# A change to a kernel

A Trainium2 kernel in raw Bass. Each change is traced through the code before it is run; then its result is given, and at the end why.

## The inputs

From the reference program:

~~~python
D_MODEL = 1024
BATCH = 1
SEQ = 512
DEPTH = 2
DEC_BATCH = 8
DEC_SEQ = 1
PAST_LEN = 512
PAGE_SIZE = 128
DEPTH_A = DEPTH // 2
DEPTH_B = DEPTH - DEPTH_A
A_HEAD = 64
A_HEADS = D_MODEL // A_HEAD
LORA_DECAY = 64
LORA_AAA = 64
LORA_MV = 32
LORA_GATE = 160
LNX_EPS = 64e-5
WINDOWS = (128, 512, 2048)
DILATIONS = (1, 4, 16)
N_GROUPS_B = len(WINDOWS)
B_HEAD = 64
B_HEADS_PER_GROUP = D_MODEL // B_HEAD
B_KV_HEADS = 4
B_REP = B_HEADS_PER_GROUP // B_KV_HEADS
QBLOCK = 128
N_BUCKETS = 32
MAX_DISTANCE = 2048
MOE_GROUPS = 4
MOE_EXPERTS_PER_GROUP = 4
MOE_EXPERTS = MOE_GROUPS * MOE_EXPERTS_PER_GROUP
MOE_TOP_K = 2
MOE_HIDDEN = 512
ALPHA = (2.0 * DEPTH) ** 0.25
BETA = (8.0 * DEPTH) ** -0.25
LN_EPS = 1e-5
kernel_name = 'yoco_rwkv7_dilated_hmoe_step'
~~~

The reference program's inputs, by name, type and shape:

~~~text
x_prompt: float32 [1, 512, 1024]
x_sample: float32 [8, 1, 1024]
state_a_wkv: float32 [1, 8, 16, 64, 64]
state_a_shift: float32 [1, 8, 1024]
cache_kv_g0: float32 [8, 128, 2, 4, 64]
cache_kv_g1: float32 [8, 512, 2, 4, 64]
cache_kv_g2: float32 [8, 512, 2, 4, 64]
ln_g: float32 [2, 2, 1024]
ln_b: float32 [2, 2, 1024]
a_mu: float32 [1, 6, 1024]
a_w_rkv: float32 [1, 3, 1024, 1024]
a_w0: float32 [1, 1024]
a_w1: float32 [1, 1024, 64]
a_w2: float32 [1, 64, 1024]
a_a0: float32 [1, 1024]
a_a1: float32 [1, 1024, 64]
a_a2: float32 [1, 64, 1024]
a_v0: float32 [0, 1024]
a_v1: float32 [0, 1024, 32]
a_v2: float32 [0, 32, 1024]
a_g1: float32 [1, 1024, 160]
a_g2: float32 [1, 160, 1024]
a_k_k: float32 [1, 1024]
a_k_a: float32 [1, 1024]
a_r_k: float32 [1, 16, 64]
a_lnx_g: float32 [1, 1024]
a_lnx_b: float32 [1, 1024]
a_w_o: float32 [1, 1024, 1024]
b_w_kv: float32 [1024, 3, 2, 4, 64]
b_w_q: float32 [1, 1024, 3072]
b_w_o: float32 [1, 1024, 1024]
rel_bias: float32 [32, 48]
moe_w_gc: float32 [2, 1024, 4]
moe_b_gc: float32 [2, 4]
moe_w_gf: float32 [2, 1024, 4, 4]
moe_b_gf: float32 [2, 4, 4]
moe_w_gate: float32 [2, 16, 1024, 512]
moe_w_up: float32 [2, 16, 1024, 512]
moe_w_down: float32 [2, 16, 512, 1024]
~~~

## The kernel

This version passes the check below. Parts that the changes do not touch are left out, as marked.

~~~python
import math
from contextlib import ExitStack
import numpy as np
import concourse.bass as bass
from concourse import mybir
F32 = mybir.dt.float32
I32 = mybir.dt.int32
U32 = mybir.dt.uint32
ACT = mybir.ActivationFunctionType
ALU = mybir.AluOpType
AX = mybir.AxisListType.X
D = 1024
# ... lines 13 to 16 left out
KT = D // 128
# ... lines 18 to 36 left out
CAP = 96
SUBS = CAP // 32
# ... lines 39 to 86 left out
def constants():
# ... lines 88 to 90 left out
    c.add("ident", np.eye(128, dtype=np.float32))
# ... lines 92 to 119 left out
class Core:
# ... lines 121 to 157 left out
    def c(self, name, rows=128):
        at, n = self.layout.at[name]
        return self.const[0:rows, at:at + n]
# ... lines 161 to 177 left out
    def take_chunk(self, pe):
        i = self.used
        pe.wait_ge(self.landed[self.slot_of[i]], self.lands_at[i])
        self.used += 1
        return self.slots[self.slot_of[i]]
# ... lines 183 to 188 left out
        self.core, self.chunks = core, chunks
    def upto(self, sp, used_here, stop, pool=range(RING)):
        core = self.core
# ... lines 192 to 194 left out
def to_feature_major(core, rows, feats, feed=None, wait=None):
    nc, ps = core.nc, core.banks
    turned, copied = core.sem("turned"), core.sem("turn_copied")
    core.used_at_block = core.used
    with nc.Block() as block:
# ... lines 200 to 204 left out
        def _(pe):
            for b in range(2 * TILES):
# ... lines 207 to 210 left out
                for q in range(4):
                    kt = 4 * half + q
                    ins = pe.transpose(ps[b % 8][:, q * 128:q * 128 + n], rows[0:n, tile, kt * 128:(kt + 1) * 128],
                                       core.c("ident")[0:n, 0:n])
# ... lines 215 to 223 left out
def time_mix_projections(core, vecs, out, kk, feed, low_dram):
    nc, ps, io = core.nc, core.banks, core.io
    with ExitStack() as own:
# ... lines 227 to 243 left out
        S = core.sem
# ... lines 245 to 255 left out
        core.used_at_block = core.used
        with nc.Block() as block:
# ... lines 258 to 293 left out
            def _(pe):
                ident = core.c("ident")
                pe.wait_ge(ident_in, 16)
                for t in range(TILES):
# ... lines 298 to 302 left out
                    for kt in range(KT):
                        bank = ps[2 * (t % 4) + kt // 4]
                        ins = pe.transpose(bank[:, (kt % 4) * 128:(kt % 4) * 128 + n], xrows[t][:, kt * 128:(kt + 1) * 128], ident[0:n, 0:n])
# ... lines 306 to 308 left out
                pe.transpose(ps[2][:, 0:104], vrows, ident[0:104, 0:104]).then_inc(vec_turned, 1)
                pe.wait_ge(shift_in, 16)
                pe.wait_ge(kept_hi, 2)
                for kt in range(KT):
                    ins = pe.transpose(ps[3][:, kt * 8:kt * 8 + 8], shrows[:, kt * 128:(kt + 1) * 128], ident[0:REQ, 0:REQ])
# ... lines 314 to 333 left out
                w = as_k(256)(core.take_chunk(pe))
# ... lines 335 to 343 left out
                for c in range(1, 4):
                    w = as_k(256)(core.take_chunk(pe))
# ... lines 346 to 370 left out
                for mt in range(KT):
                    job = WAK + 3 * mt
                    if mt % 2 == 0:
                        w = as_k(256)(core.take_chunk(pe))
# ... lines 375 to 387 left out
                for mt in range(KT):
                    if mt % 2 == 0:
                        w = as_k(256)(core.take_chunk(pe))
# ... lines 391 to 470 left out
            def _(act):
# ... lines 472 to 501 left out
                evacuate(GATE, low_ga, ACT.Sigmoid)
                evacuate(GATE + 1, low_gb, ACT.Sigmoid, rows=slice(0, 32))
# ... lines 504 to 506 left out
                for mt in range(KT):
                    job = WAK + 3 * mt
                    evacuate(job, out["w"][:, mt], ACT.Sigmoid, bias=vecs[:, 48 + mt:49 + mt])
                    evacuate(job + 1, out["a"][:, mt], ACT.Sigmoid, bias=vecs[:, 56 + mt:57 + mt])
# ... lines 511 to 526 left out
def time_mix_chunks(core, f, kk):
    nc, ps, io = core.nc, core.banks, core.io
    QUADS = PAIRS // 2
    with ExitStack() as own:
# ... lines 531 to 566 left out
        S = core.sem
# ... lines 568 to 580 left out
        ident = core.c("ident")
# ... lines 582 to 592 left out
        with nc.Block() as block:
# ... lines 594 to 616 left out
            def _(pe):
                def warm(n):
                    for i in range(n):
                        pe.matmul(ps[i % 2][:, :], ident, core.const[:, 0:512], start=True, stop=True)
# ... lines 621 to 635 left out
                def turn_t(k, l):
# ... lines 637 to 644 left out
                    for q in range(QUADS):
                        ins = pe.transpose(ps[2][:, 128 * q:128 * q + 128], Tt[k % 2][:, q], ident)
# ... lines 647 to 676 left out
                def turn_v_b(c):
                    pe.wait_ge(ks_copied, 2 * c + 2)
                    for q in range(QUADS):
                        ins = pe.transpose(ps[3][:, 128 * q:128 * q + 128], VS[c % 2][:, 2 * q:2 * q + 2], ident)
                    ins.then_inc(v_ready, 1)
                    for q in range(QUADS):
                        ins = pe.transpose(ps[4][:, 128 * q:128 * q + 128], B[c % 2][:, 2 * q:2 * q + 2], ident)
                    ins.then_inc(bt_ready, 1)
                def turn_k(c):
                    pe.wait_ge(v_copied, c + 1)
                    for q in range(QUADS):
                        ins = pe.transpose(ps[3][:, 128 * q:128 * q + 128], K[c % 2][:, 2 * q:2 * q + 2], ident)
                    ins.then_inc(kt_ready, 1)
                def turn_vector(n):
                    if n:
                        pe.wait_ge(vec_copied, 2 * n)
                    for kt in range(KT):
                        ins = pe.transpose(ps[5 + kt // 4][0:REQ, (kt % 4) * 128:(kt % 4 + 1) * 128], names[n][1][:, kt, SEQ:ROWS], ident)
# ... lines 695 to 713 left out
                def turn_w(c):
# ... lines 715 to 717 left out
                    for q in range(QUADS):
                        ins = pe.transpose(ps[7][:, 128 * q:128 * q + 128], WT[:, 2 * q:2 * q + 2], ident)
# ... lines 720 to 1000 left out
        with nc.Block() as block:
            @block.tensor
            def _(pe):
                for p in range(PAIRS):
                    ins = pe.transpose(ps[p // 4][0:64, (p % 4) * 128:(p % 4) * 128 + 128], M[:, p], core.c("ident"))
                ins.then_inc(done, 1)
                pe.wait_ge(back, 16)
                for kt in range(KT):
                    ins = pe.transpose(ps[2][:, kt * 8:kt * 8 + 8], yrows[:, kt * 128:(kt + 1) * 128], ident[0:REQ, 0:REQ])
# ... lines 1010 to 1026 left out
    nc, ps, io = core.nc, core.banks, core.io
# ... lines 1028 to 1032 left out
        S = core.sem
# ... lines 1034 to 1039 left out
        core.used_at_block = core.used
# ... lines 1041 to 1161 left out
def output_rows(core, z, rows, feed, stop):
    nc, ps = core.nc, core.banks
    mm, ev = core.sem("out_product"), core.sem("out_added")
    req, req_added = core.sem("request_product"), core.sem("request_added")
    core.used_at_block = core.used
    with nc.Block() as block:
# ... lines 1168 to 1171 left out
        def _(pe):
            job = 0
            for q in range(4):
                w = as_k(256)(core.take_chunk(pe))
# ... lines 1176 to 1201 left out
def norm_rows(core, rows, layer, which, stores, combine=None, final_rows=None, then=None):
# ... lines 1203 to 1216 left out
        core.used_at_block = core.used
# ... lines 1218 to 1309 left out
def gate_up(slot, i, q):
    return slot.rearrange("p (m k n) -> p m k n", m=2, k=2)[:, :, i, 128 * q:128 * q + 128]
def expert_layer(core, rows, x, layer, plan, feed, stop):
    nc, ps, io = core.nc, core.banks, core.io
    with ExitStack() as own:
        extra = core.sb(own, "ring_extra", [128, EXTRA, SLOT])
        core.slots = core.slots[0:RING] + [extra[:, i] for i in range(EXTRA)]
# ... lines 1317 to 1328 left out
        xT = core.sb(own, "xT", [128, KT, CAP])
        sg = core.sb(own, "sg", [128, SUBS, 128])
        hid = core.sb(own, "hid", [128, SUBS, 128])
        hT = core.sb(own, "hT", [128, SUBS, 128])
        lgT = xT[:, :, :].rearrange("p k t -> p (k t)")
        over = hid[:, :, :].rearrange("p u k -> p (u k)")[:, 0:112].rearrange("p (e k) -> p e k", e=16)
        ge = hT[:, :, :].rearrange("p u k -> p (u k)")[:, 0:16 * SPILLS].rearrange("p (w e) -> p w e", e=16)
        yo = [core.sb(own, f"yo{i}", [128, SUBS, 256]) for i in range(2)]
# ... lines 1337 to 1342 left out
        gu, sd, gd, hd = core.sem("gate_up"), core.sem("sigmoid"), core.sem("gated"), core.sem("hidden")
        ht, hc = core.sem("hidden_turned"), core.sem("hidden_copied")
        yd, yc, ys = core.sem("down"), core.sem("down_copied"), [core.sem(f"down_stored{i}") for i in range(2)]
        v = {n: core.sem("spill_" + n) for n in ("x_turned", "x_copied", "gate_up", "sigmoid", "gated", "hidden",
                                                 "turned", "h_copied", "down", "y_copied", "stored", "slot_free", "x_landed", "passed")}
        v_landed = [core.sem(f"spill_weights_landed{j}") for j in range(2)]
        core.used_at_block = core.used
        steps = {}
        turned_in = (2, 7)
# ... lines 1352 to 1354 left out
        with nc.Block() as block:
            @block.vector
            def _(dve):
# ... lines 1358 to 1362 left out
                    dve.wait_ge(d, count["n"])
                def by_tile(a):
                    return a.rearrange("p (o e) -> p o e", o=1).to_broadcast([128, TILES, a.shape[1]])
                step(dve.memset(L[:, 4, :], 0.0))
                step(dve.memset(at[:, 0, :], 0.0))
                for b in range(0, 2 * TILES, 2):
                    tile, n = b // 2, tile_rows(b // 2)
                    dve.wait_ge(turned, b + 1)
                    src = ps[b % 8][:, :].rearrange("p (q t) -> p q t", q=4)[:, :, 0:n]
                    dve.tensor_copy(x[:, 0:4, tile * 128:tile * 128 + n], src).then_inc(copied, 1)
                dve.wait_ge(lg, 1)
                dve.tensor_copy(lgT[:, 0:HALF], ps[0][:, 0:HALF]).then_inc(lgc, 1)
                dve.wait_ge(lt, 1)
                step(dve.tensor_reduce(L[:, 0:4, :], ps[2][:, :].rearrange("p (t g c) -> p t c g", t=4, g=4)[:, :, 0:20, :], AX, ALU.add))
                dve.wait_ge(lt, 2)
                step(dve.tensor_reduce(L[0:REQ, 4, :], ps[3][0:REQ, 0:128].rearrange("p (g c) -> p c g", g=4)[:, 0:20, :], AX, ALU.add))
                dve.wait_ge(core.router_landed, 16 * 8)
                step(dve.tensor_tensor(L[:, :, :], L[:, :, :], by_tile(br), ALU.add))
                Lg = L[:, :, 0:4]
                rank4 = by_tile(core.c("rank16")[:, 0:4])
                rank16 = by_tile(core.c("rank16"))
                step(dve.tensor_reduce(s[:, :, 0:1], Lg, AX, ALU.max))
                step(dve.tensor_tensor(g[:, :, :, 1], Lg, s[:, :, 0:1].to_broadcast([128, TILES, 4]), ALU.subtract), "group_logits")
                step(dve.scalar_tensor_tensor(g[:, :, :, 0], g[:, :, :, 1], 0.0, rank4, ALU.is_ge, ALU.mult))
                step(dve.tensor_reduce(s[:, :, 1:2], g[:, :, :, 0], AX, ALU.max))
                step(dve.tensor_tensor(g[:, :, :, 0], g[:, :, :, 0], s[:, :, 1:2].to_broadcast([128, TILES, 4]), ALU.is_lt))
                other = g[:, :, :, 0:1].to_broadcast([128, TILES, 4, 4])
                step(dve.scalar_tensor_tensor(le[:, 0].rearrange("p t (g e) -> p t g e", g=4), other, NEG,
                                              L[:, :, 4:20].rearrange("p t (g e) -> p t g e", g=4), ALU.mult, ALU.add))
                for k in range(2):
                    m = s[:, :, 2 + k:3 + k]
                    step(dve.tensor_reduce(m, le[:, 0], AX, ALU.max))
                    step(dve.tensor_tensor(o[:, k], le[:, 0], m.to_broadcast([128, TILES, 16]), ALU.is_equal))
                    step(dve.tensor_tensor(o[:, k], o[:, k], rank16, ALU.mult))
                    step(dve.tensor_reduce(s[:, :, 4:5], o[:, k], AX, ALU.max))
                    step(dve.tensor_tensor(o[:, k], o[:, k], s[:, :, 4:5].to_broadcast([128, TILES, 16]), ALU.is_equal))
                    if k == 0:
                        step(dve.scalar_tensor_tensor(le[:, 0], o[:, 0], 3.0 * NEG, le[:, 0], ALU.mult, ALU.add))
                step(dve.tensor_tensor(s[:, :, 5:6], s[:, :, 3:4], s[:, :, 2:3], ALU.subtract), "pair_logit")
                for k in range(2):
                    step(dve.tensor_tensor(o[:, k], o[:, k], core.c("valid").rearrange("p (t o) -> p t o", o=1).to_broadcast([128, TILES, 16]), ALU.mult))
                step(dve.tensor_tensor(o[:, 2], o[:, 0], o[:, 1], ALU.add), "selected")
                dve.wait_ge(ex, 2)
                step(dve.tensor_reduce(s[:, :, 6:7], g[:, :, :, 2], AX, ALU.add))
                step(dve.scalar_tensor_tensor(s[:, :, 6:7], s[:, :, 7:8], 1.0, s[:, :, 6:7], ALU.add, ALU.mult))
                step(dve.reciprocal(plan["weights"][:, 0, :].rearrange("p (t o) -> p t o", o=1), s[:, :, 6:7]))
                step(dve.tensor_tensor(plan["weights"][:, 1, :].rearrange("p (t o) -> p t o", o=1),
                                       plan["weights"][:, 0, :].rearrange("p (t o) -> p t o", o=1), s[:, :, 7:8], ALU.mult))
                dve.wait_ge(rk, 2)
                total = ps[5][:, 0:80].rearrange("p (t e) -> p t e", t=TILES)
                for t in range(TILES - 1):
                    step(dve.tensor_tensor(at[:, t + 1, :], total[:, t, :], at[:, t, :], ALU.add))
                step(dve.tensor_tensor(cnt[:, 0], total[:, 4, :], at[:, 4, :], ALU.add))
                step(dve.tensor_tensor(le[:, 0], ps[4][:, 0:80].rearrange("p (t e) -> p t e", t=TILES), at[:, :, :], ALU.add))
                step(dve.tensor_tensor(le[:, 0], le[:, 0], by_tile(core.c("place")), ALU.add))
                step(dve.tensor_tensor(over[:, :, :], cnt[:, 0].rearrange("p (e o) -> p e o", o=1).to_broadcast([128, 16, 7]),
                                       core.c("steps").rearrange("p (o k) -> p o k", o=1).to_broadcast([128, 16, 7]), ALU.is_gt))
                step(dve.tensor_reduce(cnt[:, 1], over[:, :, :], AX, ALU.add))
                step(dve.tensor_tensor_scan(cnt[:, 2], core.c("ones")[:, 0:16], cnt[:, 1], 0.0, ALU.mult, ALU.add))
                step(dve.tensor_tensor(cnt[:, 3], cnt[:, 2], cnt[:, 1], ALU.subtract))
                step(dve.scalar_tensor_tensor(cnt[:, 3], cnt[:, 3], float(SPILL), core.c("spilled"), ALU.mult, ALU.add))
                step(dve.tensor_tensor(le[:, 1], le[:, 0], by_tile(core.c("full")), ALU.is_ge))
                step(dve.tensor_tensor(le[:, 1], le[:, 1], by_tile(cnt[:, 3]), ALU.mult))
                step(dve.tensor_tensor(le[:, 0], le[:, 0], le[:, 1], ALU.add))
                for k in range(2):
                    step(dve.tensor_tensor(le[:, 1], le[:, 0], o[:, k], ALU.mult))
                    step(dve.tensor_reduce(sf[:, k], le[:, 1], AX, ALU.add))
                    step(dve.tensor_copy(plan["slots"][:, k, :], sf[:, k, :]), f"slots{k}")
                step(dve.tensor_tensor(ge[:, :, :], core.c("spillno").rearrange("p (w e) -> p w e", e=16),
                                       cnt[:, 2:3, :].to_broadcast([128, SPILLS, 16]), ALU.is_ge))
                step(dve.tensor_reduce(ef[:, :], ge[:, :, :], AX, ALU.add))
                step(dve.tensor_scalar(ef[:, :], ef[:, :], 15.0, None, ALU.min))
                step(dve.tensor_copy(plan["expert"][:, :], ef[:, :]))
                step(dve.tensor_copy(plan["spills"][:, :], cnt[:, 2, 15:16]), "plan")
                def take(e):
                    if e:
                        dve.wait_ge(gu, SUBS * e)
                    for h in range(2):
                        dve.wait_ge(xt, 2 * e + h + 1)
                        dve.tensor_copy(xT[:, 4 * h:4 * h + 4, :], ps[5 + h][:, :].rearrange("p (q t) -> p q t", q=4)[:, :, 0:CAP]).then_inc(xc, 1)
# ... lines 1443 to 1456 stand in the diff
                        dve.wait_ge(v["x_turned"], i + 2)
                        for h in range(2):
                            ins = dve.tensor_copy(xT[:, 4 * h:4 * h + 4, 0:SPILL], ps[5 + h][:, :].rearrange("p (q t) -> p q t", q=4)[:, :, 0:SPILL])
                            ins.then_inc(v["x_copied"], 1)
                        for u in range(2):
                            dve.wait_ge(v["sigmoid"], 2 * i + u + 1)
                            dve.tensor_tensor(sg[:, u], sg[:, u], ps[u][:, 0:128], ALU.mult).then_inc(v["gated"], 1)
                            dve.wait_ge(v["gated"], 2 * i + u + 1)
                            dve.tensor_tensor(hid[:, u], sg[:, u], ps[u][:, 128:256], ALU.mult).then_inc(v["hidden"], 1)
                        for u in range(2):
                            dve.wait_ge(v["turned"], 2 * i + u + 1)
                            dve.tensor_copy(hT[:, u], ps[turned_in[u]][:, 0:128]).then_inc(v["h_copied"], 1)
                take(0)
                for e in range(EXPERTS):
                    gated(e, 0)
                    gated(e, 1)
                    if e + 1 < EXPERTS:
                        take(e + 1)
                    gated(e, 2)
                    for u in range(SUBS):
                        take_hidden(e, u)
            @block.sync
            def _(sp):
                feed.upto(sp, 0, stop, every)
                gate = io["moe_w_gate"][layer].rearrange("e (k p) n -> e p k n", p=128)
                up = io["moe_w_up"][layer].rearrange("e (k p) n -> e p k n", p=128)
                down = io["moe_w_down"][layer].rearrange("e (k p) n -> e p k n", p=128)
                half = lambda slot, m: slot[:, 1024 * m:1024 * m + 1024].rearrange("p (k n) -> p k n", k=2)
                sp.wait_ge(d, steps["plan"])
                n = spills(sp)
                with sp.Fori(0, SPILLS) as i:
                    with sp.If(i < n):
                        e = sp.value_load(plan["expert"][0:1, bass.ds(i, 1)], min_val=0, max_val=EXPERTS - 1)
                        pick = lambda w: w[bass.ds(e, 1)].rearrange("o p k n -> (o p) k n")
                        for j in range(4):
                            sp.wait_ge(v["slot_free"], 6 * i + j + 1)
                            sp.dma_start(half(v_ring[j % 2], 0), pick(gate)[:, 2 * j:2 * j + 2]).then_inc(v_landed[j % 2], 16)
                            sp.dma_start(half(v_ring[j % 2], 1), pick(up)[:, 2 * j:2 * j + 2]).then_inc(v_landed[j % 2], 16)
                            if j == 0:
                                sp.wait_ge(scat, 16 * 2 * TILES)
                                sp.wait_ge(v["x_turned"], i + 1)
                                sp.dma_start(v_x[:, :], core.expert_in[bass.ds(SPILL_AT + SPILL * i, 128), :]).then_inc(v["x_landed"], 16)
                        for j in range(2):
                            sp.wait_ge(v["slot_free"], 6 * i + 4 + j + 1)
                            sp.dma_start(v_ring[j].rearrange("p (k n) -> p k n", k=2), pick(down)[:, 2 * j:2 * j + 2]).then_inc(v_landed[j], 16)
                feed.upto(sp, 6 * EXPERTS, stop, every)
            @block.scalar
            def _(act):
                for b in range(1, 2 * TILES, 2):
                    tile, n = b // 2, tile_rows(b // 2)
                    act.wait_ge(turned, b + 1)
                    src = ps[b % 8][:, :].rearrange("p (q t) -> p q t", q=4)[:, :, 0:n]
                    act.activation(x[:, 4:8, tile * 128:tile * 128 + n], src, ACT.Copy).then_inc(copied, 1)
                act.wait_ge(lg, 2)
                act.activation(lgT[:, HALF:ROWS], ps[1][:, 0:HALF], ACT.Copy).then_inc(lgc, 1)
                act.wait_ge(d, steps["group_logits"])
                act.activation(g[:, :, :, 2], g[:, :, :, 1], ACT.Exp).then_inc(ex, 1)
                act.wait_ge(d, steps["pair_logit"])
                act.activation(s[:, :, 7:8], s[:, :, 5:6], ACT.Exp).then_inc(ex, 1)
                act.sem_inc(v["y_copied"], 2)
                act.sem_inc(v["stored"], 64)
                act.wait_ge(d, steps["plan"])
                n = spills(act)
                with act.Fori(0, SPILLS) as i:
                    with act.If(i < n):
                        for u in range(2):
                            act.wait_ge(v["gate_up"], 2 * i + u + 1)
                            act.activation(sg[:, u], ps[u][:, 0:128], ACT.Sigmoid).then_inc(v["sigmoid"], 1)
                        act.wait_ge(v["stored"], 64 * i + 64)
                        for u in range(2):
                            act.wait_ge(v["down"], 2 * i + u + 1)
                            act.activation(v_y[:, u], ps[3 + u][:, 0:256], ACT.Copy).then_inc(v["y_copied"], 1)
                        act.wait_ge(v["y_copied"], 2 * i + 4)
                        dst = out_rows(SPILL_AT + SPILL * i, 2)
                        for r in range(4):
                            act.dma_start(dst[r], v_y[32 * r:32 * r + 32, :, :]).then_inc(v["stored"], 16)
                def sigmoid(e):
                    for u in range(SUBS):
                        i = SUBS * e + u
# ... lines 1536 to 1542 stand in the diff
                    for u in range(SUBS):
                        i = SUBS * e + u
                        act.wait_ge(yd, i + 1)
                        act.activation(yo[e % 2][:, u], ps[3 + i % 2][:, 0:256], ACT.Copy).then_inc(yc, 1)
                    act.wait_ge(yc, SUBS * e + SUBS)
                    dst = out_rows(CAP * e, SUBS)
                    for r in range(4):
                        act.dma_start(dst[r], yo[e % 2][32 * r:32 * r + 32, :, :]).then_inc(ys[e % 2], 16)
                for e in range(EXPERTS + 1):
                    if e < EXPERTS:
                        sigmoid(e)
                    if e:
                        results(e - 1)
                for b in range(2):
                    act.wait_ge(ys[b], 64 * (EXPERTS // 2))
                act.wait_ge(v["stored"], 64 * n + 64)
                act.sem_inc(v["passed"], 1)
            @block.tensor
            def _(pe):
                for b in range(2 * TILES):
                    tile, half = divmod(b, 2)
                    n = tile_rows(tile)
                    if b >= 8:
                        pe.wait_ge(copied, b)
                    for q in range(4):
                        kt = 4 * half + q
                        ins = pe.transpose(ps[b % 8][:, q * 128:q * 128 + n], rows[0:n, tile, kt * 128:(kt + 1) * 128],
                                           core.c("ident")[0:n, 0:n])
                    ins.then_inc(turned, 1)
                pe.wait_ge(copied, 2 * TILES)
                pe.wait_ge(core.router_landed, 16 * 8)
                for h in range(2):
                    for j in range(2):
                        for q in range(4):
                            ins = pe.matmul(ps[h][32 * q:32 * q + 32, 0:HALF], wr[:, 2 * q + j, :], x[:, 2 * q + j, h * HALF:(h + 1) * HALF],
                                            start=j == 0, stop=j == 1)
                    ins.then_inc(lg, 1)
                pe.wait_ge(lgc, 2)
                for t in range(TILES):
                    n = tile_rows(t)
                    ins = pe.transpose(ps[2 + t // 4][0:n, (t % 4) * 128:(t % 4) * 128 + 128], lgT[:, t * 128:t * 128 + n], core.c("ident"))
                    if t >= 3:
                        ins.then_inc(lt, 1)
                pe.wait_ge(d, steps["selected"])
                chosen = o[:, 2].rearrange("p t e -> p (t e)")
                pe.matmul(ps[4][:, 0:80], core.c("earlier"), chosen, start=True, stop=True).then_inc(rk, 1)
                pe.matmul(ps[5][:, 0:80], core.c("ones"), chosen, start=True, stop=True).then_inc(rk, 1)
                def turn_x(e):
                    pe.wait_ge(xl[e % 2], 16 * (e // 2) + 16)
                    for h in range(2):
                        for q in range(4):
                            kt = 4 * h + q
                            ins = pe.transpose(ps[5 + h][:, q * 128:q * 128 + CAP], xe[e % 2][0:CAP, kt * 128:(kt + 1) * 128], core.c("ident")[0:CAP, 0:CAP])
# ... lines 1596 to 1605 stand in the diff
                n = spills(pe)
                with pe.Fori(0, SPILLS) as i:
                    with pe.If(i < n):
                        pe.wait_ge(v["x_landed"], 16 * i + 16)
                        for kt in range(KT):
                            ins = pe.transpose(ps[5 + kt // 4][:, kt % 4 * 128:kt % 4 * 128 + 128], v_x[:, kt * 128:(kt + 1) * 128], core.c("ident"))
                        ins.then_inc(v["x_turned"], 1)
                        pe.wait_ge(v["x_copied"], 2 * i + 2)
                        for j in range(4):
                            pe.wait_ge(v_landed[j % 2], 80 * i + 32 * (j // 2) + 32)
                            for u in range(2):
                                for kt in (2 * j, 2 * j + 1):
                                    for q in range(4):
                                        ins = pe.matmul(ps[u][32 * q:32 * q + 32, 0:256], xT[:, kt, 32 * u:32 * u + 32], gate_up(v_ring[j % 2], kt % 2, q),
                                                        start=kt == 0, stop=kt == KT - 1)
                                if j == 3:
                                    ins.then_inc(v["gate_up"], 1)
                            pe.drain().then_inc(v["slot_free"], 1)
                        for u in range(2):
                            pe.wait_ge(v["hidden"], 2 * i + u + 1)
                            pe.transpose(ps[turned_in[u]][:, 0:128], hid[:, u], core.c("ident")).then_inc(v["turned"], 1)
                        pe.wait_ge(v["h_copied"], 2 * i + 2)
                        pe.wait_ge(v["y_copied"], 2 * i + 2)
                        for j in range(2):
                            pe.wait_ge(v_landed[j], 80 * i + 80)
                            for u in range(2):
                                for k in (2 * j, 2 * j + 1):
                                    for r in range(4):
                                        ins = pe.matmul(ps[3 + u][32 * r:32 * r + 32, 0:256], hT[:, u, 32 * k:32 * k + 32],
                                                        v_ring[j].rearrange("p (k n) -> p k n", k=2)[:, k % 2, 256 * r:256 * r + 256],
                                                        start=k == 0, stop=k == 3)
                                if j == 1:
                                    ins.then_inc(v["down"], 1)
                            pe.drain().then_inc(v["slot_free"], 1)
# ... lines 1640 to 1657 stand in the diff
                        i = SUBS * e + u
                        pe.wait_ge(hc, i + 1)
                        if i >= 2:
                            pe.wait_ge(yc, i - 1)
                        for k in range(4):
                            for r in range(4):
                                ins = pe.matmul(ps[3 + i % 2][32 * r:32 * r + 32, 0:256], hT[:, u, 32 * k:32 * k + 32],
                                                w[k // 2][:, k % 2, 256 * r:256 * r + 256], start=k == 0, stop=k == 3)
                            if u == SUBS - 1 and k == 1:
                                ins.then_inc(core.slot_free, 1)
                        ins.then_inc(yd, 1)
                turn_x(0)
                for e in range(EXPERTS + 1):
                    if e < EXPERTS:
                        gate_and_up(e)
                        if e + 1 < EXPERTS:
                            turn_x(e + 1)
                        pe.drain().then_inc(core.slot_free, 1)
                    if e:
                        down(e - 1)
                    if e < EXPERTS:
                        for u in range(SUBS):
                            turn_hidden(e, u)
                    if e:
                        pe.drain().then_inc(core.slot_free, 1)
            @block.gpsimd
            def _(pool):
                for k in range(2):
                    pool.wait_ge(d, steps[f"slots{k}"])
                    for t in range(TILES):
                        n = tile_rows(t)
                        pool.indirect_dma_start(out=core.expert_in, out_offset=bass.IndirectOffsetOnAxis(ap=plan["slots"][0:n, k, t:t + 1], axis=0),
                                                in_=rows[0:n, t, :], in_offset=None).then_inc(scat, 16)
                pool.wait_ge(scat, 16 * 2 * TILES)
                for e in range(EXPERTS):
                    if e >= 2:
                        pool.wait_ge(xt, 2 * (e - 2) + 2)
                    pool.dma_start(xe[e % 2][0:CAP, :], core.expert_in[CAP * e:CAP * e + CAP, :]).then_inc(xl[e % 2], 16)
        core.slots = core.slots[0:RING]
def moe(core, rows, x, layer, stores, feed, stop, next_stop):
    with ExitStack() as own:
        plan = {"slots": core.sb(own, "slots", [128, 2, TILES], I32), "weights": core.sb(own, "weights", [128, 2, TILES]),
                "expert": core.sb(own, "expert", [128, SPILLS], I32), "spills": core.sb(own, "spills", [128, 1], I32)}
        expert_layer(core, rows, x, layer, plan, feed, stop)
        norm_rows(core, rows, layer, 1, stores, plan, then=(feed, next_stop))
def shared_kv(core, x, feed, kF, v0, vcl, bias):
    nc, ps, io = core.nc, core.banks, core.io
    outs = (io["kv_g0_prompt"], io["kv_g1_prompt"], io["kv_g2_prompt"])
    souts = (io["kv_g0_sample"], io["kv_g1_sample"], io["kv_g2_sample"])
    core.used_at_block = core.used
    with ExitStack() as own:
        kv = core.sb(own, "kv", [128, TILES, 1536])
        mm, ev, tr, tc = core.sem("kv_product"), core.sem("kv_copied"), core.sem("k_turned"), core.sem("k_copied")
        st, vl = core.sem("kv_stored"), core.sem("v_landed")
        req, req_added = core.sem("kv_request_product"), core.sem("kv_request_added")
        with nc.Block() as block:
            @block.gpsimd
            def _(pool):
                bias.store(pool)
            @block.sync
            def _(sp):
                feed.upto(sp, 6, KV_END)
                feed.upto(sp, 6, KV_END + 2, range(2))
                sp.wait_ge(st, 16 * 12)
                for g in range(2):
                    for c in range(4):
                        src = outs[1 + g][0].rearrange("(i c) s n d -> c i s (n d)", c=4)[c, :, 1, :]
                        sp.dma_start(vcl[:, g, c, :], src).then_inc(vl, 16)
                sp.wait_ge(vl, 128)
            @block.tensor
            def _(pe):
                job = 0
                for q in range(6):
                    w = as_k(256)(core.take_chunk(pe))
                    for t in range(4):
                        if job >= 6:
                            pe.wait_ge(ev, job - 5)
                        for kt in range(KT):
                            ins = pe.matmul(ps[job % 6][:, 0:256], x[:, kt, t * 128:(t + 1) * 128], w[:, kt, :], start=kt == 0, stop=kt == KT - 1)
                        ins.then_inc(mm, 1)
# ... lines 1738 to 1744 left out
                for g in range(3):
                    pe.wait_ge(ev, 24)
                    for a in range(2):
                        for t in range(TILES):
# ... lines 1749 to 1751 left out
                            pe.transpose(ps[6 + job % 2][:, 0:n], kv[0:n, t, g * 512 + a * 128:g * 512 + a * 128 + 128],
                                         core.c("ident")[0:n, 0:n]).then_inc(tr, 1)
# ... lines 1754 to 1795 left out
        self.core, self.ac, self.rel = core, ac, rel
# ... lines 1797 to 1807 left out
        for g, (lo, hi, _) in enumerate(self.parts):
# ... lines 1809 to 1813 left out
        for g, (lo, hi, _) in enumerate(self.parts):
            dve.tensor_copy(self.v[:, lo:hi], self.core.banks[g][0:HEADS, 0:hi - lo])
    def store(self, pool):
        for g, (lo, hi, _) in enumerate(self.parts):
# ... lines 1818 to 1831 left out
def decode_and_prompt_attention(core, ac, qF, kF, v0, vcl, rel, bias, z, feed, rows):
    nc, ps, io = core.nc, core.banks, core.io
# ... lines 1834 to 1836 left out
    core.used_at_block = core.used
    by_row = lambda slot: slot.rearrange("p (r c) -> p r c", r=REQ)
    KT = core.slots[2].rearrange("p (j k) -> p j k", j=16)
# ... lines 1840 to 1843 left out
    with ExitStack() as own:
# ... lines 1845 to 1859 left out
        kt, kc, qb, sr = core.sem("keys_turned"), core.sem("keys_copied"), core.sem("masked_q"), core.sem("dec_scores")
# ... lines 1861 to 1865 left out
        with nc.Block() as block:
# ... lines 1867 to 1895 left out
            def _(pe):
                def turn_keys(g, i):
# ... lines 1898 to 1900 left out
                    for j in range(4 if g < 2 else 16):
                        r, a = divmod(4 * i + j if g < 2 else j, 2)
                        n = nk[g]
                        ins = pe.transpose(ps[6][:, j * n:j * n + n], keys[g][0:n, r, a * 128:(a + 1) * 128], core.c("ident")[0:n, 0:n])
# ... lines 1905 to 1920 left out
                def dec_turn():
                    pe.wait_ge(rd, 1)
                    for i, (lo, hi) in enumerate(((0, 128), (128, 256), (256, 312))):
                        ins = pe.transpose(ps[7][0:hi - lo, 128 * i:128 * i + 128], Ar[:, lo:hi], core.c("ident"))
# ... lines 1925 to 1936 left out
                def dec_pick():
                    pe.wait_ge(r2, 1)
                    pick = core.c("ident").rearrange("p (n q h l) -> p q l n h", n=KVH, q=REQ, h=2)
# ... lines 1940 to 1960 left out
                def turn(p):
                    j = pairs[p][2]
                    w = 32 * (j + 1)
                    for s in range(2):
# ... lines 1965 to 1971 left out
                        for k in range(1 if j == 0 else 0, 2):
                            pe.transpose(o[:, k * 128:(k + 1) * 128], t[:, k * 128:(k + 1) * 128], core.c("ident"))
                        for k in range(2):
                            ins = pe.transpose(o[0:w, (2 + k) * 128:(3 + k) * 128], t[:, 256 + k * w:256 + (k + 1) * w], core.c("ident"))
# ... lines 1976 to 2000 left out
                for q in range(12):
                    w = core.take_chunk(pe).rearrange("p (k r c) -> p k r c", k=8, r=2)
# ... lines 2003 to 2203 left out
        core = Core(nc, st, io)
# ... lines 2205 to 2270 left out
~~~

## The check

Each version is built for the chip and then run in the instruction-level simulator with its race detector on. The run must end, and the outputs must be finite and agree with the reference within bounds. A version can fail by a data race, a semaphore race, a deadlock, NaN or inf, wrong values, a read of memory that it has not written, or a refusal by the build. The simulator fills memory that was never written with NaN and refuses most reads of bytes that still belong to an earlier tile. The race detector takes semaphore waits and drains, with what follows from them, as order. Queue order serves between TensorE's matmuls and transposes, except in the row-tile case below; on another engine it does not order a compute instruction's write after an earlier compute instruction's read, whatever the distance. It also counts as data races, when nothing orders them, two engines on one PSUM bank and 32-partition quadrant, reads included; two matmuls from different row tiles of one tiling mode into one bank and quadrant; and two Pool instructions in which different Q7 cores both read or both write the same 16 partitions, the cores being counted from each operand's start partition. A wait on an engine's compute instruction covers its earlier compute instructions. Most reads of SBUF or PSUM bytes last written under another tensor's name are refused, padding included.

## Change 1, to the kernel above

~~~diff
--- before.py
+++ after.py
@@ -1443,14 +1443,14 @@
                 def gated(e, u):
                     i = SUBS * e + u
                     dve.wait_ge(sd, i + 1)
-                    dve.tensor_tensor(sg[:, u], sg[:, u], ps[i % 2][:, 0:128], ALU.mult).then_inc(gd, 1)
+                    dve.tensor_tensor(sg[:, u], sg[:, u], ps[u][:, 0:128], ALU.mult).then_inc(gd, 1)
                     dve.wait_ge(gd, i + 1)
                     if e:
                         dve.wait_ge(ht, i - SUBS + 1)
-                    dve.tensor_tensor(hid[:, u], sg[:, u], ps[i % 2][:, 128:256], ALU.mult).then_inc(hd, 1)
+                    dve.tensor_tensor(hid[:, u], sg[:, u], ps[u][:, 128:256], ALU.mult).then_inc(hd, 1)
                 def take_hidden(e, u):
                     dve.wait_ge(ht, SUBS * e + u + 1)
-                    dve.tensor_copy(hT[:, u], ps[turned_in[(SUBS * e + u) % 2]][:, 0:128]).then_inc(hc, 1)
+                    dve.tensor_copy(hT[:, u], ps[7][:, 128 * u:128 * u + 128]).then_inc(hc, 1)
                 n = spills(dve)
                 with dve.Fori(0, SPILLS) as i:
                     with dve.If(i < n):
@@ -1536,7 +1536,7 @@
                         act.wait_ge(gu, i + 1)
                         if e:
                             act.wait_ge(hd, i - SUBS + 1)
-                        act.activation(sg[:, u], ps[i % 2][:, 0:128], ACT.Sigmoid).then_inc(sd, 1)
+                        act.activation(sg[:, u], ps[u][:, 0:128], ACT.Sigmoid).then_inc(sd, 1)
                 def results(e):
                     if e >= 2:
                         act.wait_ge(ys[e % 2], 64 * (e // 2))
@@ -1596,10 +1596,10 @@
                         ins.then_inc(xt, 1)
                 def turn_hidden(e, u):
                     i = SUBS * e + u
-                    if i >= 2:
-                        pe.wait_ge(hc, i - 1)
+                    if e:
+                        pe.wait_ge(hc, SUBS * e)
                     pe.wait_ge(hd, i + 1)
-                    pe.transpose(ps[turned_in[i % 2]][:, 0:128], hid[:, u], core.c("ident")).then_inc(ht, 1)
+                    pe.transpose(ps[7][:, 128 * u:128 * u + 128], hid[:, u], core.c("ident")).then_inc(ht, 1)
                 pe.sem_inc(v["x_turned"], 1)
                 pe.sem_inc(v["slot_free"], 2)
                 pe.wait_ge(d, steps["plan"])
@@ -1640,18 +1640,19 @@
                 pe.wait_ge(v["y_copied"], 2 * n + 2)
                 def gate_and_up(e):
                     pe.wait_ge(xc, 2 * e + 2)
-                    w = [core.take_chunk(pe) for _ in range(4)]
-                    for u in range(SUBS):
-                        i = SUBS * e + u
-                        if i >= 2:
-                            pe.wait_ge(hd, i - 1)
-                        for kt in range(KT):
+                    if e:
+                        pe.wait_ge(hd, SUBS * e)
+                    for kt in range(KT):
+                        if kt % 2 == 0:
+                            w = core.take_chunk(pe)
+                        for u in range(SUBS):
                             for q in range(4):
-                                ins = pe.matmul(ps[i % 2][32 * q:32 * q + 32, 0:256], xT[:, kt, 32 * u:32 * u + 32], gate_up(w[kt // 2], kt % 2, q),
+                                ins = pe.matmul(ps[u][32 * q:32 * q + 32, 0:256], xT[:, kt, 32 * u:32 * u + 32], gate_up(w, kt % 2, q),
                                                 start=kt == 0, stop=kt == KT - 1)
                             if u == SUBS - 1 and kt in (1, 3, 5):
                                 ins.then_inc(core.slot_free, 1)
-                        ins.then_inc(gu, 1)
+                            if kt == KT - 1:
+                                ins.then_inc(gu, 1)
                 def down(e):
                     w = [core.take_chunk(pe).rearrange("p (k n) -> p k n", k=2) for _ in range(2)]
                     for u in range(SUBS):
~~~

### Trace

1. The hunks in diff order.
 - DVE `gated`: both reads of the gate and up products move from `ps[i % 2]` to `ps[u]`, banks 0 to 2, for `sg` and `hid`; semaphores `sd`, `gd`, `ht`, `hd` stay.
 - DVE `take_hidden`: the read moves from alternate banks 2 and 7 to `ps[7][:, 128 * u:128 * u + 128]`; `ht` and `hc` stay.
 - ACT `sigmoid`: the read moves to `ps[u]`.
 - PE `turn_hidden`: the wait `hc >= i - 1` becomes `hc >= SUBS * e` for e > 0; the transpose writes bank 7 at column 128u.
 - PE `gate_and_up`: the `kt` loop goes outside `u`, a chunk is taken at every even `kt`, `hd >= SUBS * e` replaces the wait per sub-block, the product goes to `ps[u]`, and `gu` rises at `kt == KT - 1`.

2. Constants: CAP = 96 gives SUBS = 3, and KT = 8. The gate and up products fill columns 0:256 of banks 0, 1 and 2. The turned hidden blocks fill columns 0:384 of bank 7, which is 1536 of 2048 bytes. `down` uses banks 3 and 4, and `turn_x` uses 5 and 6. No two of these uses share a bank in the steady loop; the three turned blocks now sit together in bank 7.

3. Does the interleaved accumulation break a partial sum? For one u and q, `kt` runs 0 to 7 with start at `kt == 0`. The three groups open at once are in three banks, and the four q in one bank are in four quadrants. The Trainium skill's page on PSUM says a first matmul clears bits over the bank and the quadrants it writes only, so no group clears another's bits. That suspicion is closed.

4. Are the chunks freed in time and in order? In expert e, chunks are taken at kt = 0, 2, 4, 6. The increments of `core.slot_free` come at u = 2 with kt = 1, 3, 5, after the last reader of each chunk, and the fourth comes from `pe.drain().then_inc(core.slot_free, 1)` after `gate_and_up` and `turn_x`. That is four frees for four chunks, as before, and each follows the last matmul on its chunk. Closed by `if u == SUBS - 1 and kt in (1, 3, 5):`.

5. Can the new `hd` wait lock up? At e = 0 there is no such wait. At e = 1 PE waits `hd >= 3`. DVE reaches `gated(0, 2)` after `gated(0, 0)`, `gated(0, 1)` and `take(1)`; `take(1)` needs `gu >= 3`, given by PE in `gate_and_up(0)`, and `xt >= 4`, given by `turn_x(1)` in the same trip. `sd` comes from ACT, which waits only on `gu` at e = 0. So `hd` reaches 3 without `gate_and_up(1)`.
 At e = 1 `gated(1, 0)` waits `ht >= 1`, which `turn_hidden(0, 0)` gave in trip 0. At e = 15 `gate_and_up` waits `hd >= 45`, met by `gated(14, 2)` in the same way. The loop has no cycle.

6. Are banks 0 to 2 safe on reuse? The `hd >= 3e` wait covers all of DVE's reads of the former expert, and ACT's reads precede DVE's through `sd`. Within an expert, `gu` for u = 0 rises while PE goes on to bank 1, so ACT on bank 0 meets PE on another bank. ACT on bank u + 1 and DVE on bank u are apart too. At e = 0, bank 2 was last read by DVE in the router reduction, ahead of `steps["selected"]` for which PE waited, or in the spill block, closed by `pe.wait_ge(v["h_copied"], 2 * i + 2)`. This part holds.

7. Is `xT` overwritten early? `take(e + 1)` waits `gu >= 3(e + 1)`, and the last increment now follows the last matmul that reads `xT`. Closed.

8. Bank 7 across experts: `turn_hidden(1, 0)` waits `hc >= 3`, after all three copies of expert 0. That closes the reuse from one expert to the next; `hid` and `hT` are kept as before by waits on the DVE side.

9. Bank 7 inside one expert: what keeps the PE write for u = 2 away from the DVE read for u = 0? At e = 0, PE runs `pe.wait_ge(hd, i + 1)` with values 1, 2, 3 and then writes columns 0:128, 128:256 and 256:384. The wait on `hc` is skipped, since `if e:` is false.
 DVE's order is `gated(0, 0)`, `gated(0, 1)`, `take(1)`, `gated(0, 2)`, then `take_hidden(0, 0)`. The third `gated` raises `hd` to 3, and this releases the third transpose. DVE then meets `dve.wait_ge(ht, SUBS * e + u + 1)`, which is `ht >= 1`, already given by the first transpose.
 So the copy of columns 0:128 of bank 7 stands behind `gated(0, 2)` in DVE's order, the transpose into columns 256:384 of bank 7 follows its increment, and neither waits on the other.

10. Could another wait order them? The copy would need `ht >= 3`, but in expert 0 only `take_hidden(0, 2)` asks for that, after the copies of u = 0 and u = 1. The transpose would need `hc >= 1`; the removed `pe.wait_ge(hc, i - 1)` gave exactly that for i = 2, and the new wait asks for `hc >= 0` experts' worth at e = 0 and `hc >= 3e` later, which says nothing of this expert's copies. The same holds for `take_hidden(e, 1)`, with `ht >= 3e + 2`, against the third transpose.
 At e = 8, PE waits `hc >= 24` and `hd >= 25, 26, 27`, while DVE's first copy waits `ht >= 25`: the gap is the same. At e = 15 it is unchanged.

11. Does it matter that the columns are disjoint? Both accesses cover 128 partitions, so all four quadrants of bank 7. The Trainium skill's PSUM page states that a TensorE write and a VectorE read on one bank and quadrant collide even at disjoint columns, and that the hardware does not arbitrate. The check counts the same pair as a data race.
 The old code put adjacent blocks in banks 2 and 7, and its `hc` wait covered the return to a bank; packing all three into bank 7 takes away that separation.

12. Weighing: operands are legal (fp32, 128 columns, inside one bank), no wait forms a cycle, and values would be right were the accesses kept apart. The unordered pair on bank 7 exists for every expert from e = 0, with both sides released by the same `hd` increment. A race detector that takes only waits and drains, with what follows from them, as order between engines should report PE's third transpose against DVE's first copy. The forecast is a data race of the PSUM bank kind.

Verdict before the run: it fails with a data race (chance of passing: 4 in 100).

### Result

The version failed with a data race.

~~~text
PsumBankConflict: PSUM bank conflict (core 0): DVE READ(bank7) and the earlier PE WRITE(bank7) both use PSUM bank 7, partitions 0-31, and nothing orders them: the earlier instruction is PE instruction #3760 and engine DVE is only synchronized with PE instructions through #3759.
Prior Instruction I-7870 :  PE Matmult wait:S[hidden_215]>=2 out=[dt.float32@bank7_set+128:[[512, 128], [1, 128]]] in=[dt.float32@const_1_set:[[1949, 128], [1, 128]], dt.float32@hid_191_set+128:[[384, 128], [1, 128]]] start_tensor_calc=True stop_tensor_calc=True is_transpose=True tile_size=(128, 128) tile_position=(0, 0)  update:S[hidden_turned_216]++1
Current Instruction I-6367 : DVE TensorCopy wait:S[hidden_turned_216]>=1 out=[dt.float32@hT_192_set:[[384, 128], [1, 128]]] in=[dt.float32@bank7_set:[[512, 128], [1, 128]]]  update:S[hidden_copied_217]++1
~~~

## Trying a fix

Steps 9 and 10 found this missing order. The message names its second-transpose form: PE #3760 waits `hidden` >= 2 and writes `bank7` at +128, while DVE's first copy waits `hidden_turned` >= 1, covering PE only through #3759. Each copy must await all three transposes.

~~~diff
--- before.py
+++ after.py
@@ -1450,5 +1450,5 @@
                     dve.tensor_tensor(hid[:, u], sg[:, u], ps[u][:, 128:256], ALU.mult).then_inc(hd, 1)
                 def take_hidden(e, u):
-                    dve.wait_ge(ht, SUBS * e + u + 1)
+                    dve.wait_ge(ht, SUBS * e + SUBS)
                     dve.tensor_copy(hT[:, u], ps[7][:, 128 * u:128 * u + 128]).then_inc(hc, 1)
                 n = spills(dve)
~~~

Every copy of expert e now follows its third transpose, and `hc >= SUBS * e` already holds the next expert's transposes behind all three copies. No cycle arises: the third transpose needs `hd` at 3e + 3, which `gated(e, 2)` gives before any `take_hidden(e, u)`, and `down(e - 1)` needs only older copies. No count or space changes. The remaining risk is a fault elsewhere in the reordered chunk loop that this race hid. Chance of passing: 94 in 100.

The patched version passed the check.

The run confirms that one wait closes the reported fault and that no second fault shows in the check; the patched version was not run on a chip. The patch cures it and keeps every part of the change. It gives up starting the first two copies before the third transpose, which one bank allows only where a wait also keeps the later transposes behind the copy. A wait of PE on `hc >= i` in `turn_hidden` is another place, which no run tested, so "Each copy must await all three transposes" holds only while PE's waits stay as they are.

## Why change 1 failed

The message gives the deciding rule, and the Trainium skill's PSUM page agrees: a TensorE write and a VectorE read in one bank and quadrant may not overlap. In the unmodified kernel, neighbouring blocks went to banks 2 and 7, and `pe.wait_ge(hc, i - 1)` guarded the return to a bank.

On a chip an overlap raises PSUM_COLLISION and can spoil the data read, so harm is possible when the timing meets (not run).

The trace in hindsight. The forecast of a data race was right, and steps 9 to 11 decided it. Step 12 is false in "PE's third transpose against DVE's first copy": the reported writer is the second transpose. Step 12 is also false in "both sides released by the same `hd` increment": the copy only stands behind `gated(0, 2)` in DVE's queue and waits on `ht`, while the third transpose waits on `hd`. Steps 9 and 10 look only at the third transpose and miss that the second is unordered with the first copy too. The third-transpose pair is equally unordered, but is not the one reported. The pass of the patched version, which keeps the loop change in `gate_and_up`, agrees with steps 3 to 7 in the simulator; the check found no second fault there.

To carry over. When blocks once kept in alternating PSUM banks are packed into one bank, check that each evacuation is ordered, by a wait on one side or the other, against every TensorE write to the same bank and quadrants, since a wait for its own columns alone leaves the later writes unordered.
